# A change to a kernel

A Trainium2 kernel in Tile for eight cores. Each change is traced through the code before it is run; then its result is given, and at the end why.

## The inputs

From the reference program:

~~~python
D_MODEL = 2048
BATCH = 1
SEQ = 256
DEPTH = 1
GRID_W = 64
EPS = 1e-6
ROPE_THETA = 10000.0
DA_HEADS = 4
DA_HEAD_DIM = 128
DA_WIDTH = DA_HEADS * 2 * DA_HEAD_DIM
Q_BLOCK = 128
NA_HEADS = 8
NA_HEAD_DIM = 128
NA_WIDTH = NA_HEADS * NA_HEAD_DIM
NA_KH_MAX = 8
NA_KW = 16
D_FF = 4 * D_MODEL
N_BRANCHES = 2
IN_SPLITS = [DA_WIDTH, DA_WIDTH, DA_WIDTH, NA_WIDTH, NA_WIDTH, NA_WIDTH, N_BRANCHES * D_MODEL]
IN_COLS = sum(IN_SPLITS)
kernel_name = "hybrid_diffattn_neighattn_gated_encoder"
_drawn_inputs = setup_float32
def setup_float32(seed: int = 0) -> dict:
    key = jax.random.key(0)
    ks = jax.random.split(key, 20)
    f32 = jnp.float32
    def nrm(k, shape, scale):
        return jax.random.normal(k, shape, f32) * scale
    def gain(k, n):
        return 1.0 + 0.05 * jax.random.normal(k, (DEPTH, n), f32)
    return {
        "x": jax.random.normal(ks[0], (BATCH, SEQ, D_MODEL), f32),
        "w_in": nrm(ks[1], (DEPTH, D_MODEL, IN_COLS), D_MODEL ** -0.5),
        "w_branch_a": nrm(ks[2], (DEPTH, DA_WIDTH, D_MODEL), DA_WIDTH ** -0.5),
        "w_branch_b": nrm(ks[3], (DEPTH, NA_WIDTH, D_MODEL), NA_WIDTH ** -0.5),
        "w_out": nrm(ks[4], (DEPTH, D_MODEL, D_MODEL), D_MODEL ** -0.5),
        "norm_mix_pre": gain(ks[5], D_MODEL),
        "norm_mix_post": gain(ks[6], D_MODEL),
        "norm_mlp_pre": gain(ks[7], D_MODEL),
        "norm_mlp_post": gain(ks[8], D_MODEL),
        "lam_q1": nrm(ks[9], (DEPTH, DA_HEAD_DIM), 0.1),
        "lam_k1": nrm(ks[10], (DEPTH, DA_HEAD_DIM), 0.1),
        "lam_q2": nrm(ks[11], (DEPTH, DA_HEAD_DIM), 0.1),
        "lam_k2": nrm(ks[12], (DEPTH, DA_HEAD_DIM), 0.1),
        "subln_w": gain(ks[13], 2 * DA_HEAD_DIM),
        "na_rpb": nrm(ks[14], (DEPTH, NA_HEADS, 2 * NA_KH_MAX - 1, 2 * NA_KW - 1), 0.1),
        "w_up": nrm(ks[15], (DEPTH, D_MODEL, D_FF), D_MODEL ** -0.5),
        "w_down": nrm(ks[16], (DEPTH, D_FF, D_MODEL), D_FF ** -0.5),
    }
def setup_float32(seed=0):
    import zlib
    import numpy as np
    out = dict(_drawn_inputs(seed))
    spreads = {}
    factors = {'na_rpb': 3.514}
    for name, (base, spread) in spreads.items():
        noise = np.random.default_rng([zlib.crc32(name.encode()), seed]).standard_normal(out[name].shape)
        drawn = base * np.exp(spread * noise) if base else spread * noise
        out[name] = __import__('jax').numpy.asarray(drawn.astype(out[name].dtype))
    for name, factor in factors.items():
        out[name] = (out[name] * factor).astype(out[name].dtype)
    return out
def setup_inputs():
    return {k: jnp.asarray(v).astype(jnp.bfloat16) for k, v in setup_float32(0).items()}
~~~

## The kernel

This version passes the check below.

~~~python
import numpy as np
import ml_dtypes
import concourse.bass as bass
import concourse.tile as tile
from concourse import mybir
BF = mybir.dt.bfloat16
F32 = mybir.dt.float32
A = mybir.AluOpType
AF = mybir.ActivationFunctionType
X = mybir.AxisListType.X
ALL = ("core_a", "core_b", "hbm")
EPS = 1e-6
def input_shard_spec():
    return {
        "w_branch_a": (None, None, ALL),
        "w_branch_b": (None, None, ALL),
        "w_out": (None, None, ALL),
        "w_up": (None, None, ALL),
        "w_down": (None, ALL, None),
        "norm_mix_post": (None, ALL),
    }
def _tables():
    inv = 1.0 / (10000.0 ** (np.arange(0, 128, 2, dtype=np.float32) / 128.0))
    ang = np.arange(256, dtype=np.float32)[:, None] * inv[None, :].astype(np.float32)
    cos, sin = np.cos(ang).T, np.sin(ang).T
    rope = np.zeros((3, 128, 512), np.float32)
    rope[0, :, :256] = np.concatenate([cos, cos], 0)
    rope[0, :, 256:] = np.concatenate([-sin, sin], 0)
    rope[1, :, :256] = 1.0
    rope *= 128.0 ** -0.25
    co = np.zeros((3, 128, 16), np.float32)
    co[0, :, 0:4] = [1, 1, 0, 0]
    co[0, :, 4:8] = [0, 0, -1, -1]
    co[0, :, 8:10] = [1, 0]
    co[0, :, 10:12] = [0.8, 0.0]
    co[1, :, 0:4] = [1, 0, 0, 1]
    co[1, :, 8:10] = [0, 1]
    co[1, :, 10:12] = [0.0, 1.0]
    win = np.zeros((3, 128, 2, 64), np.float32)
    for qr in range(64):
        qc = 63 - qr
        s = min(max(qc - 8, 0), 48)
        win[1, [qr, 64 + qr], 1, :] = -1e30
        win[1, [qr, 64 + qr], 1, s:s + 16] = 0.0
        win[1, [qr, 64 + qr], 0, s:s + 16] = 1.0
    ident = np.eye(128, dtype=np.float32)
    J = np.zeros((128, 128), np.float32)
    for i in range(2):
        for q in range(64):
            J[i * 64 + 63 - q, i * 64 + q] = 1.0
    blk = (np.arange(128)[:, None] % 16 == np.arange(128)[None, :] % 16).astype(np.float32)
    typed = np.concatenate([rope, co, win.reshape(3, 128, 128)], 2).reshape(384, 656)
    return typed, np.concatenate([ident, J, blk], 1)
def kernel(tc, ins, outs):
    nc = tc.nc
    V, S, P, T, SP = nc.vector, nc.scalar, nc.gpsimd, nc.tensor, nc.sync
    bf = ml_dtypes.bfloat16
    typed_np, cb_np = _tables()
    d_ty = nc.inline_tensor(typed_np, name="t_typed")
    d_cb = nc.inline_tensor(cb_np.astype(bf), name="t_cb")
    x, out = ins["x"], outs[0]
    with tc.sbuf_pool(name="sb", bufs=1) as sb, tc.psum_pool(name="ps", bufs=1) as pp:
        def t(shape, dt=BF, name=None):
            return sb.tile(shape, dt, name=name)
        def ps(tag, shape, dt=F32, bufs=1):
            return pp.tile(shape, dt, name="p" + tag, tag=tag, bufs=bufs)
        def rot(shape, dt=F32):
            return ps("r", shape, dt, 3)
        att = [t([128, 8, 2, 128], name=f"att{h}") for h in range(2)]
        mixg = [t([128, 8, 2, 128], name=f"mixg{h}") for h in range(2)]
        st = [t([8, 128], F32, name=f"st{h}") for h in range(2)]
        ywg = att
        rs = [a[:].rearrange("p r j n -> p r (j n)") for a in mixg]
        fin = [a[:].rearrange("p r j n -> p r (j n)") for a in att]
        shared = [a[:] for g in (att, mixg, st) for a in g]
        with tc.collective(replica_groups=[list(range(8))], shared_outs=shared, sems=10) as cc, \
                tc.manual_schedule():
            sE1, sE2, sE3, sD, sF = [cc.sems[2 * i:2 * i + 2] for i in range(5)]
            rowA, rowB = t([16, 128], name="rowA"), t([20, 128], name="rowB")
            S.dma_start(out=rowA[:], in_=ins["norm_mix_pre"][0].rearrange("(c p) -> c p", p=128))
            cb = t([128, 384], name="cb")
            S.dma_start(out=cb[:], in_=d_cb[:, :])
            ident, Jm = cb[:, 0:128], cb[:, 128:256]
            S.preload_act_table(AF.Exp)
            pidA = nc.scalar.partition_id()
            ty = t([128, 656], F32, name="ty")
            S.dma_start(out=ty[:], in_=d_ty[bass.ds((pidA >> 2) * 128, 128), :])
            rope, co, win = ty[:, 0:512], ty[:, 512:528], ty[:, 528:656].rearrange("p (a b) -> p a b", a=2)
            rpb = ins["na_rpb"][0].rearrange("h a b -> (h a b)")
            hoff = (pidA & 3) * 930
            G = t([128, 2, 219], name="G")
            for i in range(2):
                base = rpb[bass.ds(hoff + (5 - i) * 31 - 48, 465 + 63 + 219)]
                S.dma_start(out=G[64 * i:64 * i + 64], in_=bass.AP(
                    base.tensor, base.offset, [[1, 64], [465, 2], [1, 219]], runtime_checks=base.runtime_checks))
            P.dma_start(out=rowB[0:16, :], in_=ins["norm_mlp_pre"][0].rearrange("(c p) -> c p", p=128))
            P.dma_start(out=rowB[16:18, :], in_=ins["subln_w"][0].rearrange("(c p) -> c p", p=128))
            P.dma_start(out=rowB[18:20, :], in_=ins["norm_mix_post"][0].rearrange("(c p) -> c p", p=128))
            lamr = t([128, 4, 128], name="lamr")
            for i, n in enumerate(("lam_q1", "lam_k1", "lam_q2", "lam_k2")):
                P.dma_start(out=lamr[:, i, :], in_=ins[n][0:1, :].to_broadcast([128, 128]))
            wpL = t([128, 256], name="wpL")
            P.dma_start(out=wpL[:], in_=ins["norm_mlp_post"][0].rearrange("(c f) -> c f", c=8).unsqueeze(1)
                        .to_broadcast([8, 16, 256]))
            big = []
            def gate(loads, inst):
                for ld in loads:
                    tc.add_manual_dep(ld.ins, inst.ins.name,
                                      mybir.DependencyInfo(mybir.DependencyClass.Sync, mybir.DependencyReason.DATA),
                                      reason="exchange first")
            def load(dst, src):
                i = SP.dma_start(out=dst, in_=src)
                if len(big) >= 5:
                    tc.add_manual_dep(i.ins, big[-5].ins.name,
                                      mybir.DependencyInfo(mybir.DependencyClass.Sync, mybir.DependencyReason.DATA),
                                      reason="bounded queue")
                big.append(i)
                return i
            xs = t([128, 2, 2048], name="xs")
            wqk = t([128, 2, 16, 256], name="wqk")
            wv = t([128, 16, 256], name="wv")
            wg = t([128, 2, 16, 256], name="wg")
            wbr = t([128, 2, 8, 256], name="wbr")
            wo = t([128, 16, 256], name="wo")
            wu = t([128, 16, 1024], name="wu")
            wd3 = t([128, 2, 2048], name="wd3")
            wdv = [wqk[:].rearrange("p b c n -> p (b c n)").rearrange("p (k n) -> p k n", k=4),
                   wv[:].rearrange("p c n -> p (c n)").rearrange("p (k n) -> p k n", k=2), wd3[:]]
            wd = [wdv[0][:, k] for k in range(4)] + [wdv[1][:, k] for k in range(2)] + [wdv[2][:, k] for k in range(2)]
            win_r = ins["w_in"][0].rearrange("(c p) n -> p c n", p=128)
            xr = x[0].rearrange("(h p) d -> p h d", p=128)
            def ld_x(i):
                load(xs[:, :, 512 * i:512 * i + 512], xr[:, :, 512 * i:512 * i + 512])
            def ld_qk(c):
                for b in range(2):
                    load(wqk[:, b, c:c + 4, :], win_r[:, c:c + 4, bass.ds(qoff + 1024 * b, 256)])
            ld_x(0)
            ld_x(1)
            pidS = nc.sync.partition_id()
            qoff = pidS * 256 + (pidS >> 2) * 2048
            ld_x(2)
            ld_x(3)
            for c in (0, 4, 8, 12):
                ld_qk(c)
            for c in range(0, 16, 4):
                load(wv[:, c:c + 4, :], win_r[:, c:c + 4, bass.ds(qoff + 2048, 256)])
            for c in range(0, 16, 4):
                for b in range(2):
                    load(wg[:, b, c:c + 4, :], win_r[:, c:c + 4, bass.ds(pidS * 256 + 6144 + 2048 * b, 256)])
            for b, n in enumerate(("w_branch_a", "w_branch_b")):
                wr = ins[n][0].rearrange("(c p) n -> p c n", p=128)
                for c in range(0, 8, 4):
                    load(wbr[:, b, c:c + 4, :], wr[:, c:c + 4, :])
            wr = ins["w_out"][0].rearrange("(c p) n -> p c n", p=128)
            for c in range(0, 16, 4):
                load(wo[:, c:c + 4, :], wr[:, c:c + 4, :])
            wr = ins["w_up"][0].rearrange("(c p) n -> p c n", p=128)
            lu = [load(wu[:, c, :], wr[:, c, :]) for c in range(16)]
            onesf = t([128, 128], F32, name="onesf")
            V.memset(onesf[:], 1.0)
            onesb = t([128, 1], name="onesb")
            V.memset(onesb[:], 1.0)
            neghalf = t([128, 2], F32, name="neghalf")
            V.memset(neghalf[:], -0.5)
            epsc = t([128, 1], F32, name="epsc")
            V.memset(epsc[:], EPS)
            identf, blkf = t([128, 128], F32, name="identf"), t([128, 128], F32, name="blkf")
            V.tensor_copy(identf[:], ident)
            V.tensor_copy(blkf[:], cb[:, 256:384])
            identf, blk = identf[:], blkf[:]
            cols = t([128, 36], F32, name="cols")
            wmix, wpre = cols[:, 0:16], cols[:, 16:32]
            def columns(row, lo, n):
                pv = rot([128, n], BF)
                T.transpose(out=pv[:], in_=row[:], identity=ident[0:n, 0:n])
                V.tensor_copy(cols[:, lo:lo + n], pv[:])
            columns(rowA, 0, 16)
            Hm = [t([128, 2, 4, 64], name=f"Hm{h}") for h in range(2)]
            for h in range(2):
                for c in range(2):
                    P.tensor_tensor(out=Hm[h][:, c], in0=_kr_ap(G[:, c, 62 * (1 - h):62 * (1 - h) + 157]),
                                    in1=win[:, 0:1, :].to_broadcast([128, 4, 64]), op=A.mult)
                P.tensor_tensor(out=Hm[h][:].rearrange("p c r k -> p (c r) k"),
                                in0=Hm[h][:].rearrange("p c r k -> p (c r) k"),
                                in1=win[:, 1:2, :].to_broadcast([128, 8, 64]), op=A.add)
            xw = t([128, 16, 256], name="xw")
            xT = t([128, 16, 256], name="xT")
            ssp = t([128, 2, 4], F32, name="ssp")
            junk = t([128, 512], F32, name="junk")
            junkv = t([128, 512], name="junkv")
            psQ, psK = ps("b0", [128, 2, 256]), ps("b1", [128, 2, 256])
            def tr(i):
                pt = rot([128, 4, 2, 128], BF)
                for k in range(4):
                    for h in range(2):
                        T.transpose(out=pt[:, k, h, :], in_=xs[:, h, (4 * i + k) * 128:(4 * i + k) * 128 + 128],
                                    identity=ident)
                pf = pt[:].rearrange("p k h n -> p k (h n)")
                V.tensor_tensor(out=xw[:, 4 * i:4 * i + 4, :], in0=pf,
                                in1=wmix[:, 4 * i:4 * i + 4].unsqueeze(2).to_broadcast([128, 4, 256]), op=A.mult)
                S.activation(xT[:, 4 * i:4 * i + 4, :], pf, AF.Copy)
                S.activation(junk[:], xs[:, 0, 512 * i:512 * i + 512], AF.Square, accum_out=ssp[:, 0, i:i + 1])
                xp = xs[:, 1, 512 * i:512 * i + 512]
                V.scalar_tensor_tensor(out=junkv[:], in0=xp, scalar=1.0, in1=xp, op0=A.mult, op1=A.mult,
                                       accum_out=ssp[:, 1, i:i + 1])
            def qk(g):
                for b, pb in enumerate((psQ, psK)):
                    for c in range(4 * g, 4 * g + 4):
                        for j in range(2):
                            T.matmul(pb[:, j, :], lhsT=wqk[:, b, c, 128 * j:128 * j + 128], rhs=xw[:, c, :],
                                     start=(c == 0 and j == 0), stop=(c == 15), skip_group_check=True)
            for i in range(4):
                tr(i)
            qk(0)
            ssx = t([128, 2], F32, name="ssx")
            rstd = t([128, 2], F32, name="rstd")
            V.tensor_reduce(ssx[:], ssp[:], axis=X, op=A.add)
            V.tensor_scalar(ssx[:], ssx[:], 1.0 / 2048, EPS, op0=A.mult, op1=A.add)
            P.tensor_tensor(out=rstd[:], in0=ssx[:], in1=neghalf[:], op=A.pow)
            dg = t([128, 2, 128], F32, name="dg")
            for h in range(2):
                V.tensor_scalar(dg[:, h, :], identf, rstd[:, h:h + 1], None, op0=A.mult)
            qk(1)
            prb = rot([128, 256])
            for h in range(2):
                T.matmul(prb[:, 128 * h:128 * h + 128], lhsT=onesf[:], rhs=dg[:, h, :], start=(h == 0), stop=True,
                         skip_group_check=True)
            rbc = t([128, 256], F32, name="rbc")
            S.activation(rbc[:], prb[:], AF.Copy)
            rp = t([128, 2, 256], name="rp")
            V.tensor_tensor(out=rp[:], in0=rope.rearrange("p (a n) -> p a n", a=2),
                            in1=rbc[:].unsqueeze(1).to_broadcast([128, 2, 256]), op=A.mult)
            qk(2)
            columns(rowB, 16, 20)
            lamp = t([128, 2, 128], F32, name="lamp")
            lam4 = t([128, 8], F32, name="lam4")
            V.tensor_tensor(out=lamp[:], in0=lamr[:].rearrange("p (a b) n -> p a b n", b=2)[:, :, 0, :],
                            in1=lamr[:].rearrange("p (a b) n -> p a b n", b=2)[:, :, 1, :], op=A.mult)
            V.tensor_reduce(lam4[:, 0:2], lamp[:], axis=X, op=A.add)
            S.activation(lam4[:, 2:4], lam4[:, 0:2], AF.Exp)
            V.tensor_tensor(out=lam4[:, 4:5], in0=lam4[:, 2:3], in1=lam4[:, 3:4], op=A.subtract)
            V.tensor_scalar(lam4[:, 5:6], lam4[:, 4:5], 0.2, None, op0=A.add)
            coef = t([128, 4], F32, name="coef")
            V.scalar_tensor_tensor(out=coef[:], in0=co[:, 4:8], scalar=lam4[:, 5:6], in1=co[:, 0:4],
                                   op0=A.mult, op1=A.add)
            colw = t([128, 2], F32, name="colw")
            V.tensor_scalar(colw[:], cols[:, 32:34], co[:, 10:11], co[:, 11:12], op0=A.mult, op1=A.add)
            wph = t([128, 2], F32, name="wph")
            V.tensor_scalar(wph[:], cols[:, 34:36], 0.5, None, op0=A.mult)
            vco = t([128, 2, 2, 2], F32, name="vco")
            for h in range(2):
                V.tensor_scalar(vco[:, :, h, :], coef[:].rearrange("p (c j) -> p c j", c=2), rstd[:, h:h + 1], None,
                                op0=A.mult)
            qk(3)
            qk_s = []
            for b, pb in enumerate((psQ, psK)):
                sw = t([128, 2, 256], name=f"sw{b}")
                S.activation(sw[0:64], pb[64:128], AF.Copy)
                S.activation(sw[64:128], pb[0:64], AF.Copy)
                t1 = t([128, 2, 256], name="rt1")
                t2 = t([128, 2, 256], name="rt2")
                o = t([128, 2, 256], name=f"qkT{b}")
                V.tensor_tensor(out=t1[:], in0=pb[:], in1=rp[:, 0:1, :].to_broadcast([128, 2, 256]), op=A.mult)
                V.tensor_tensor(out=t2[:], in0=sw[:], in1=rp[:, 1:2, :].to_broadcast([128, 2, 256]), op=A.mult)
                V.tensor_tensor(out=o[:], in0=t1[:], in1=t2[:], op=A.add)
                qk_s.append(o)
            qT, kT = qk_s
            psV = ps("b2", [128, 2, 256])
            for c in range(16):
                for h in range(2):
                    T.matmul(psV[:, h, :], lhsT=xw[:, c, 128 * h:128 * h + 128], rhs=wv[:, c, :],
                             start=(c == 0 and h == 0), stop=(c == 15), skip_group_check=True)
            vs = t([128, 2, 2, 256], name="vs")
            def vevac():
                for c in range(2):
                    V.tensor_tensor(out=vs[:, c].rearrange("p h (j n) -> p (h j) n", j=2),
                                    in0=psV[:].rearrange("p h (j n) -> p (h j) n", j=2),
                                    in1=vco[:, c].rearrange("p h j -> p (h j)").unsqueeze(2)
                                    .to_broadcast([128, 4, 128]), op=A.mult)
            wr = ins["w_down"][0].rearrange("(c p) n -> p c n", p=128)
            ldn = []
            for hh in range(2):
                for c in range(8):
                    ldn.append(load(wd[c][:, 1024 * hh:1024 * hh + 1024], wr[:, c, 1024 * hh:1024 * hh + 1024]))
            psG = [ps("b3", [128, 2, 2, 128]), ps("b4", [128, 2, 2, 128])]
            gt = [t([128, 2, 2, 128], name=f"gt{h}") for h in range(2)]
            def gates(h, lo, hi):
                for c in range(lo, hi):
                    for b in range(2):
                        for d in range(2):
                            T.matmul(psG[h][:, b, d, :], lhsT=wg[:, b, c, 128 * d:128 * d + 128],
                                     rhs=xw[:, c, 128 * h:128 * h + 128], start=(c == 0 and b == 0 and d == 0),
                                     stop=(c == 15), skip_group_check=True)
                if hi == 16:
                    gz = t([128, 4, 128], name=f"gz{h}")
                    V.tensor_tensor(out=gz[:], in0=psG[h][:].rearrange("p b d n -> p (b d) n"),
                                    in1=rbc[:, 128 * h:128 * h + 128].unsqueeze(1).to_broadcast([128, 4, 128]),
                                    op=A.mult)
                    S.activation(gt[h][:].rearrange("p b d n -> p (b d) n"), gz[:], AF.Tanh, scale=0.5)
            nms, pes, pns, ptss, ob = [[None, None] for _ in range(5)]
            def scores(h):
                s = rot([128, 2, 256])
                T.matmul(s[:].rearrange("p c k -> p (c k)"), lhsT=Jm, rhs=Hm[h][:].rearrange("p c r k -> p (c r k)"),
                         start=True, stop=False, skip_group_check=True)
                for c in range(2):
                    T.matmul(s[:, c, :], lhsT=qT[:, c, 128 * h:128 * h + 128], rhs=kT[:, c, :],
                             start=False, stop=True, skip_group_check=True)
                nm = nms[h] = t([128, 6], F32, name=f"nm{h}")
                V.tensor_reduce(nm[:, 0:2], s[:], axis=X, op=A.max, negate=True)
                pe = pes[h] = t([128, 2, 256], name=f"pe{h}")
                for c in range(2):
                    S.activation(pe[:, c, :], s[:, c, :], AF.Exp, bias=nm[:, c:c + 1], accum_out=nm[:, 2 + c:3 + c])
            def softmax(h):
                nm = nms[h]
                V.reciprocal(nm[:, 4:6], nm[:, 2:4])
                pn = pns[h] = t([128, 2, 256], name=f"pn{h}")
                for c in range(2):
                    V.tensor_scalar(pn[:, c, :], pes[h][:, c, :], nm[:, 4 + c:5 + c], None, op0=A.mult)
            def ptr(h):
                pt = rot([128, 2, 2, 128], BF)
                for c in range(2):
                    for k in range(2):
                        T.transpose(out=pt[:, c, k, :], in_=pns[h][:, c, 128 * k:128 * k + 128], identity=ident)
                ptss[h] = t([128, 2, 2, 128], name=f"pts{h}")
                S.activation(ptss[h][:], pt[:], AF.Copy)
            def pv_(h):
                o = rot([128, 256])
                for c in range(2):
                    for k in range(2):
                        T.matmul(o[:], lhsT=ptss[h][:, c, k, :], rhs=vs[:, c, k, :], start=(c == 0 and k == 0),
                                 stop=(c == 1 and k == 1))
                sm = t([128, 4], F32, name=f"sm{h}")
                S.activation(junk[:, 0:256], o[:], AF.Square, accum_out=sm[:, 0:1])
                V.tensor_scalar(sm[:, 1:2], sm[:, 0:1], 1.0 / 256, EPS, op0=A.mult, op1=A.add)
                P.tensor_tensor(out=sm[:, 2:3], in0=sm[:, 1:2], in1=neghalf[:, 0:1], op=A.pow)
                V.tensor_scalar(sm[:, 3:4], sm[:, 2:3], co[:, 8:9], co[:, 9:10], op0=A.mult, op1=A.add)
                b = ob[h] = t([128, 256], name=f"ob{h}")
                V.tensor_scalar(b[:], o[:], sm[:, 3:4], None, op0=A.mult)
            att_s = [t([128, 2, 128], name=f"atts{h}") for h in range(2)]
            def oT(h):
                pt = rot([128, 2, 128], BF)
                for j in range(2):
                    T.transpose(out=pt[:, j, :], in_=ob[h][:, 128 * j:128 * j + 128], identity=ident)
                for j in range(2):
                    i = V.tensor_scalar(att_s[h][:, j, :], pt[:, j, :], colw[:, j:j + 1], None, op0=A.mult)
                gate((lu[8:9], lu[9:12])[h], i)
                inc = cc.remote_dma_broadcast_einops(att[h][:], att_s[h][:], remote_sem=sE1[h],
                                                     repeat="R p j f -> S p R j f")
                cc.wait_inc(sE1[h], inc, acquire=[att[h][:]])
            mix_s = [t([128, 2, 128], name=f"mixs{h}") for h in range(2)]
            def mixed(h):
                pm = ps(f"b{h}", [128, 2, 2, 128])
                n = 0
                for r in range(4):
                    for j in range(2):
                        for b in range(2):
                            for d in range(2):
                                T.matmul(pm[:, b, d, :], lhsT=wbr[:, b, 2 * r + j, 128 * d:128 * d + 128],
                                         rhs=att[h][:, 4 * b + r, j, :], start=(n == 0), stop=(r == 3 and j == 1),
                                         skip_group_check=True)
                                n += 1
                m = t([128, 2, 2, 128], F32, name=f"mx{h}")
                V.scalar_tensor_tensor(out=m[:], in0=gt[h][:], scalar=1.0, in1=pm[:], op0=A.add, op1=A.mult)
                i = V.tensor_tensor(out=mix_s[h][:], in0=m[:, 0], in1=m[:, 1], op=A.add)
                gate((lu[12:14], lu[14:16])[h], i)
                inc = cc.remote_dma_broadcast_einops(mixg[h][:], mix_s[h][:], remote_sem=sE2[h],
                                                     repeat="R p j f -> S p R j f")
                cc.wait_inc(sE2[h], inc, acquire=[mixg[h][:]])
            yw_s = [t([128, 2, 128], name=f"yws{h}") for h in range(2)]
            st_s = [t([1, 128], F32, name=f"sts{h}") for h in range(2)]
            ysq = [t([128, 2, 128], name=f"ysq{h}") for h in range(2)]
            def yproj(h):
                py = ps("b2", [128, 2, 128]) if h == 0 else rot([128, 2, 128])
                for k in range(16):
                    for e in range(2):
                        T.matmul(py[:, e, :], lhsT=wo[:, k, 128 * e:128 * e + 128], rhs=mixg[h][:, k // 2, k % 2, :],
                                 start=(k == 0 and e == 0), stop=(k == 15), skip_group_check=True)
                S.activation(ysq[h][:], py[:], AF.Square, scale=0.5)
                for e in range(2):
                    V.tensor_scalar(yw_s[h][:, e, :], py[:, e, :], wph[:, e:e + 1], None, op0=A.mult)
            def ystat(h):
                pst = rot([1, 128])
                for e in range(2):
                    T.matmul(pst[:], lhsT=onesb[:], rhs=ysq[h][:, e, :], start=(e == 0), stop=(e == 1))
                i = S.activation(st_s[h][:], pst[:], AF.Copy)
                gate((ldn[0:1], ldn[1:2])[h], i)
                inc = cc.remote_dma_broadcast_einops(ywg[h][:], yw_s[h][:], remote_sem=sE3[h],
                                                     repeat="R p j f -> S p R j f")
                inc2 = cc.remote_dma_broadcast_einops(st[h][:], st_s[h][:], remote_sem=sE3[h],
                                                      repeat="R p f -> S (R p) f")
                cc.wait_inc(sE3[h], inc + inc2, acquire=[ywg[h][:], st[h][:]])
            x1T = [xs[:, h].rearrange("p (c n) -> p c n", c=16) for h in range(2)]
            hT = [xw[:, :, 128 * h:128 * h + 128] for h in range(2)]
            uT = [t([128, 8, 128], name=f"uT{h}") for h in range(2)]
            lng = [t([128, 2], F32, name=f"lng{h}") for h in range(2)]
            x1L = [t([128, 256], name=f"x1L{h}") for h in range(2)]
            def res1(h):
                pr = rot([128, 128])
                T.matmul(pr[:], lhsT=onesf[0:8, :], rhs=st[h][:], start=True, stop=True)
                l1 = t([128, 128], F32, name=f"l1{h}")
                r1 = t([128, 128], name=f"r1{h}")
                S.activation(l1[:], pr[:], AF.Ln, scale=1.0 / 2048, bias=epsc[:, 0:1])
                S.activation(r1[:], l1[:], AF.Exp, scale=-0.5)
                yv = ywg[h][:].rearrange("p r j n -> p (r j) n")
                for lo, hi in ((0, 2), (2, 4), (4, 8), (8, 12), (12, 16)):
                    s, n = slice(lo, hi), hi - lo
                    tmp = sb.tile([128, 4, 128], BF, name="x1t", bufs=3)
                    V.tensor_tensor(out=tmp[:, 0:n], in0=yv[:, s, :],
                                    in1=r1[:].unsqueeze(1).to_broadcast([128, n, 128]), op=A.mult)
                    V.tensor_tensor(out=x1T[h][:, s, :], in0=tmp[:, 0:n], in1=xT[:, s, 128 * h:128 * h + 128],
                                    op=A.add)
                    for k in range(lo, hi):
                        S.activation(hT[h][:, k, :], x1T[h][:, k, :], AF.Copy, scale=wpre[:, k:k + 1])
            pu = [None, None]
            def up(h, lo, hi):
                if lo == 0:
                    pu[h] = [ps(f"b{(3, 0)[h] + i}", [128, 4, 128]) for i in range(2)]
                for k in range(lo, hi):
                    for f in range(8):
                        T.matmul(pu[h][f // 4][:, f % 4, :], lhsT=wu[:, k, 128 * f:128 * f + 128],
                                 rhs=hT[h][:, k, :], start=(k == 0 and f % 4 == 0), stop=(k == 15),
                                 skip_group_check=True)
            def act(h):
                ur = t([128, 8, 128], name="ur")
                for i in range(2):
                    s = slice(4 * i, 4 * i + 4)
                    S.activation(ur[:, s, :], pu[h][i][:], AF.Relu)
                    V.tensor_tensor(out=uT[h][:, s, :], in0=ur[:, s, :], in1=ur[:, s, :], op=A.mult)
            pidV = nc.vector.partition_id()
            xo2 = [t([128, 2, 8, 16], name=f"xo2{h}") for h in range(2)]
            gsq = [t([128, 2], F32, name=f"gsq{h}") for h in range(2)]
            def own_a(h):
                xo = t([128, 16, 16], name=f"xo{h}")
                V.tensor_copy(xo[:], x1T[h][:, :, bass.ds(pidV * 16, 16)])
                V.tensor_copy(xo2[h][:], xo[:].rearrange("p (c i) t -> p i c t", i=2))
            def own_b(h):
                px = ps("b2", [128, 256], BF)
                for i in range(2):
                    T.transpose(out=px[:, 128 * i:128 * i + 128], in_=xo2[h][:, i].rearrange("p c t -> p (c t)"),
                                identity=ident)
                S.activation(x1L[h][:], px[:], AF.Copy)
                S.activation(junk[:, 0:256], x1L[h][:], AF.Square, accum_out=gsq[h][:, 0:1])
            def own_c(h):
                sq = gsq[h]
                pg = ps("b2", [128, 1])
                T.matmul(pg[:], lhsT=blk, rhs=sq[:, 0:1], start=True, stop=True)
                S.activation(sq[:, 1:2], pg[:], AF.Ln, scale=1.0 / 2048, bias=epsc[:, 0:1])
                V.tensor_scalar(lng[h][:, 0:1], sq[:, 1:2], -1.0, None, op0=A.mult)
                S.activation(lng[h][:, 1:2], lng[h][:, 0:1], AF.Exp, scale=2.0)
                V.tensor_scalar(lng[h][:, 1:2], lng[h][:, 1:2], 1.0 / 2048, None, op0=A.mult)
            tot = [0, 0]
            def down(h, j):
                pd = rot([128, 2, 256])
                for k in range(8):
                    T.matmul(pd[:].rearrange("p c f -> p (c f)"), lhsT=uT[h][:, k, :],
                             rhs=wd[k][:, 512 * j:512 * j + 512], start=(k == 0), stop=(k == 7))
                ds_ = sb.tile([128, 2, 256], BF, name="ds", bufs=4)
                (V.tensor_copy if j % 2 else lambda o, i: S.activation(o, i, AF.Copy))(ds_[:], pd[:])
                tot[h] += cc.remote_dma_broadcast_einops(rs[h][32 * j:32 * j + 32], ds_[:], remote_sem=sD[h],
                                                         rearrange="R (S t) c f -> S (c t) R f")
                if j == 3:
                    cc.wait_inc(sD[h], tot[h], acquire=[mixg[h][:]])
            ov = out[0].rearrange("(h r t) (c f) -> h (t c) r f", h=2, r=8, c=8)
            fst = [None, None]
            def final_a(h):
                pz = ps("b2", [128, 256])
                for r in range(8):
                    T.matmul(pz[:], lhsT=ident, rhs=rs[h][:, r, :], start=(r == 0), stop=(r == 7))
                sq = t([128, 4], F32, name=f"fsq{h}")
                S.activation(junk[:, 0:256], pz[:], AF.Square, accum_out=sq[:, 0:1])
                zw = t([128, 256], F32, name=f"zw{h}")
                V.tensor_tensor(out=zw[:], in0=pz[:], in1=wpL[:], op=A.mult)
                fst[h] = sq, zw
            def final_b(h):
                sq, zw = fst[h]
                pg = ps("b2", [128, 1])
                T.matmul(pg[:], lhsT=blk, rhs=sq[:, 0:1], start=True, stop=True)
                S.activation(sq[:, 1:2], pg[:], AF.Ln, scale=lng[h][:, 1:2], bias=epsc[:, 0:1])
                S.activation(sq[:, 2:3], sq[:, 1:2], AF.Exp, scale=-0.5, bias=lng[h][:, 0:1])
                fo = t([128, 256], name=f"fo{h}")
                V.scalar_tensor_tensor(out=fo[:], in0=zw[:], scalar=sq[:, 2:3], in1=x1L[h][:], op0=A.mult, op1=A.add)
                inc = cc.remote_dma_broadcast_einops(fin[h], fo[:], remote_sem=sF[h],
                                                     repeat="R (c t) f -> S (t c) R f", sizes={"c": 8})
                cc.wait_inc(sF[h], inc, acquire=[att[h][:]])
                SP.dma_start(out=ov[h], in_=fin[h])
            scores(0)
            scores(1)
            vevac()
            softmax(0)
            softmax(1)
            gates(0, 0, 8)
            ptr(0)
            gates(0, 8, 10)
            ptr(1)
            pv_(0)
            gates(0, 10, 12)
            pv_(1)
            gates(0, 12, 14)
            oT(0)
            gates(0, 14, 15)
            oT(1)
            gates(0, 15, 16)
            gates(1, 0, 8)
            mixed(0)
            gates(1, 8, 16)
            S.preload_act_table_set("natural_log_exp_and_others")
            mixed(1)
            yproj(0)
            ystat(0)
            yproj(1)
            ystat(1)
            res1(0)
            res1(1)
            up(0, 0, 16)
            act(0)
            own_a(0)
            up(1, 0, 8)
            own_b(0)
            own_a(1)
            up(1, 8, 16)
            act(1)
            own_c(0)
            down(0, 0)
            own_b(1)
            down(0, 1)
            own_c(1)
            down(0, 2)
            down(0, 3)
            down(1, 0)
            down(1, 1)
            final_a(0)
            down(1, 2)
            final_b(0)
            down(1, 3)
            final_a(1)
            final_b(1)
def _kr_ap(v):
    return bass.AP(v.tensor, v.offset, [list(v.ap[0]), [31, 4], [1, 64]])
~~~

## The check

Each version is built for the chip and then run in the instruction-level simulator with its race detector on. The run must end, and the outputs must be finite and agree with the reference within bounds. A version can fail by a data race, a semaphore race, a deadlock, NaN or inf, wrong values, a read of memory that it has not written, or a refusal by the build. The simulator fills memory that was never written with NaN and refuses most reads of bytes that still belong to an earlier tile. Tile gives a tile its slot at its first write; tiles of one tag take their slots in the order in which the code first writes them, while other ready work may be reordered; a deadlock over slots is found when the kernel is built. The race detector takes semaphore waits and drains, with what follows from them, as order. Queue order serves between TensorE's matmuls and transposes, except in the row-tile case below; on another engine it does not order a compute instruction's write after an earlier compute instruction's read, whatever the distance. It also counts as data races, when nothing orders them, two engines on one PSUM bank and 32-partition quadrant, reads included; two matmuls from different row tiles of one tiling mode into one bank and quadrant; and two Pool instructions in which different Q7 cores both read or both write the same 16 partitions, the cores being counted from each operand's start partition. A wait on an engine's compute instruction covers its earlier compute instructions. Most reads of SBUF or PSUM bytes last written under another tensor's name are refused, padding included.

## Change 1, to the kernel above

~~~diff
--- before.py
+++ after.py
@@ -175,14 +175,6 @@
                 T.transpose(out=pv[:], in_=row[:], identity=ident[0:n, 0:n])
                 V.tensor_copy(cols[:, lo:lo + n], pv[:])
             columns(rowA, 0, 16)
-            Hm = [t([128, 2, 4, 64], name=f"Hm{h}") for h in range(2)]
-            for h in range(2):
-                for c in range(2):
-                    P.tensor_tensor(out=Hm[h][:, c], in0=_kr_ap(G[:, c, 62 * (1 - h):62 * (1 - h) + 157]),
-                                    in1=win[:, 0:1, :].to_broadcast([128, 4, 64]), op=A.mult)
-                P.tensor_tensor(out=Hm[h][:].rearrange("p c r k -> p (c r) k"),
-                                in0=Hm[h][:].rearrange("p c r k -> p (c r) k"),
-                                in1=win[:, 1:2, :].to_broadcast([128, 8, 64]), op=A.add)
             xw = t([128, 16, 256], name="xw")
             xT = t([128, 16, 256], name="xT")
             ssp = t([128, 2, 4], F32, name="ssp")
@@ -203,15 +195,16 @@
                 xp = xs[:, 1, 512 * i:512 * i + 512]
                 V.scalar_tensor_tensor(out=junkv[:], in0=xp, scalar=1.0, in1=xp, op0=A.mult, op1=A.mult,
                                        accum_out=ssp[:, 1, i:i + 1])
-            def qk(g):
-                for b, pb in enumerate((psQ, psK)):
-                    for c in range(4 * g, 4 * g + 4):
-                        for j in range(2):
-                            T.matmul(pb[:, j, :], lhsT=wqk[:, b, c, 128 * j:128 * j + 128], rhs=xw[:, c, :],
-                                     start=(c == 0 and j == 0), stop=(c == 15), skip_group_check=True)
+            def qk(g, b):
+                pb = (psQ, psK)[b]
+                for c in range(4 * g, 4 * g + 4):
+                    for j in range(2):
+                        T.matmul(pb[:, j, :], lhsT=wqk[:, b, c, 128 * j:128 * j + 128], rhs=xw[:, c, :],
+                                 start=(c == 0 and j == 0), stop=(c == 15), skip_group_check=True)
             for i in range(4):
                 tr(i)
-            qk(0)
+            qk(0, 0)
+            qk(0, 1)
             ssx = t([128, 2], F32, name="ssx")
             rstd = t([128, 2], F32, name="rstd")
             V.tensor_reduce(ssx[:], ssp[:], axis=X, op=A.add)
@@ -220,17 +213,16 @@
             dg = t([128, 2, 128], F32, name="dg")
             for h in range(2):
                 V.tensor_scalar(dg[:, h, :], identf, rstd[:, h:h + 1], None, op0=A.mult)
-            qk(1)
-            prb = rot([128, 256])
+            Hm = [t([128, 2, 4, 64], name=f"Hm{h}") for h in range(2)]
             for h in range(2):
-                T.matmul(prb[:, 128 * h:128 * h + 128], lhsT=onesf[:], rhs=dg[:, h, :], start=(h == 0), stop=True,
-                         skip_group_check=True)
-            rbc = t([128, 256], F32, name="rbc")
-            S.activation(rbc[:], prb[:], AF.Copy)
-            rp = t([128, 2, 256], name="rp")
-            V.tensor_tensor(out=rp[:], in0=rope.rearrange("p (a n) -> p a n", a=2),
-                            in1=rbc[:].unsqueeze(1).to_broadcast([128, 2, 256]), op=A.mult)
-            qk(2)
+                for c in range(2):
+                    P.tensor_tensor(out=Hm[h][:, c], in0=_kr_ap(G[:, c, 62 * (1 - h):62 * (1 - h) + 157]),
+                                    in1=win[:, 0:1, :].to_broadcast([128, 4, 64]), op=A.mult)
+                P.tensor_tensor(out=Hm[h][:].rearrange("p c r k -> p (c r) k"),
+                                in0=Hm[h][:].rearrange("p c r k -> p (c r) k"),
+                                in1=win[:, 1:2, :].to_broadcast([128, 8, 64]), op=A.add)
+            qk(1, 0)
+            qk(1, 1)
             columns(rowB, 16, 20)
             lamp = t([128, 2, 128], F32, name="lamp")
             lam4 = t([128, 8], F32, name="lam4")
@@ -243,15 +235,27 @@
             coef = t([128, 4], F32, name="coef")
             V.scalar_tensor_tensor(out=coef[:], in0=co[:, 4:8], scalar=lam4[:, 5:6], in1=co[:, 0:4],
                                    op0=A.mult, op1=A.add)
+            vco = t([128, 2, 2, 2], F32, name="vco")
+            for h in range(2):
+                V.tensor_scalar(vco[:, :, h, :], coef[:].rearrange("p (c j) -> p c j", c=2), rstd[:, h:h + 1], None,
+                                op0=A.mult)
             colw = t([128, 2], F32, name="colw")
             V.tensor_scalar(colw[:], cols[:, 32:34], co[:, 10:11], co[:, 11:12], op0=A.mult, op1=A.add)
             wph = t([128, 2], F32, name="wph")
             V.tensor_scalar(wph[:], cols[:, 34:36], 0.5, None, op0=A.mult)
-            vco = t([128, 2, 2, 2], F32, name="vco")
+            qk(2, 0)
+            qk(2, 1)
+            qk(3, 0)
+            prb = rot([128, 256])
             for h in range(2):
-                V.tensor_scalar(vco[:, :, h, :], coef[:].rearrange("p (c j) -> p c j", c=2), rstd[:, h:h + 1], None,
-                                op0=A.mult)
-            qk(3)
+                T.matmul(prb[:, 128 * h:128 * h + 128], lhsT=onesf[:], rhs=dg[:, h, :], start=(h == 0), stop=True,
+                         skip_group_check=True)
+            rbc = t([128, 256], F32, name="rbc")
+            S.activation(rbc[:], prb[:], AF.Copy)
+            rp = t([128, 2, 256], name="rp")
+            V.tensor_tensor(out=rp[:], in0=rope.rearrange("p (a n) -> p a n", a=2),
+                            in1=prb[:].unsqueeze(1).to_broadcast([128, 2, 256]), op=A.mult)
+            qk(3, 1)
             qk_s = []
             for b, pb in enumerate((psQ, psK)):
                 sw = t([128, 2, 256], name=f"sw{b}")
@@ -266,22 +270,23 @@
                 qk_s.append(o)
             qT, kT = qk_s
             psV = ps("b2", [128, 2, 256])
-            for c in range(16):
-                for h in range(2):
-                    T.matmul(psV[:, h, :], lhsT=xw[:, c, 128 * h:128 * h + 128], rhs=wv[:, c, :],
-                             start=(c == 0 and h == 0), stop=(c == 15), skip_group_check=True)
+            def vproj(lo, hi):
+                for c in range(lo, hi):
+                    for h in range(2):
+                        T.matmul(psV[:, h, :], lhsT=xw[:, c, 128 * h:128 * h + 128], rhs=wv[:, c, :],
+                                 start=(c == 0 and h == 0), stop=(c == 15), skip_group_check=True)
             vs = t([128, 2, 2, 256], name="vs")
-            def vevac():
-                for c in range(2):
+            def vevac(c):
+                if c:
                     V.tensor_tensor(out=vs[:, c].rearrange("p h (j n) -> p (h j) n", j=2),
                                     in0=psV[:].rearrange("p h (j n) -> p (h j) n", j=2),
                                     in1=vco[:, c].rearrange("p h j -> p (h j)").unsqueeze(2)
                                     .to_broadcast([128, 4, 128]), op=A.mult)
-            wr = ins["w_down"][0].rearrange("(c p) n -> p c n", p=128)
-            ldn = []
-            for hh in range(2):
-                for c in range(8):
-                    ldn.append(load(wd[c][:, 1024 * hh:1024 * hh + 1024], wr[:, c, 1024 * hh:1024 * hh + 1024]))
+                else:
+                    for h in range(2):
+                        for j in range(2):
+                            S.activation(vs[:, c, h, 128 * j:128 * j + 128], psV[:, h, 128 * j:128 * j + 128], AF.Copy,
+                                         scale=vco[:, c, h, j:j + 1])
             psG = [ps("b3", [128, 2, 2, 128]), ps("b4", [128, 2, 2, 128])]
             gt = [t([128, 2, 2, 128], name=f"gt{h}") for h in range(2)]
             def gates(h, lo, hi):
@@ -297,7 +302,7 @@
                                     in1=rbc[:, 128 * h:128 * h + 128].unsqueeze(1).to_broadcast([128, 4, 128]),
                                     op=A.mult)
                     S.activation(gt[h][:].rearrange("p b d n -> p (b d) n"), gz[:], AF.Tanh, scale=0.5)
-            nms, pes, pns, ptss, ob = [[None, None] for _ in range(5)]
+            nms, pes, pns, ptss, ob, sms = [[None, None] for _ in range(6)]
             def scores(h):
                 s = rot([128, 2, 256])
                 T.matmul(s[:].rearrange("p c k -> p (c k)"), lhsT=Jm, rhs=Hm[h][:].rearrange("p c r k -> p (c r k)"),
@@ -306,9 +311,9 @@
                     T.matmul(s[:, c, :], lhsT=qT[:, c, 128 * h:128 * h + 128], rhs=kT[:, c, :],
                              start=False, stop=True, skip_group_check=True)
                 nm = nms[h] = t([128, 6], F32, name=f"nm{h}")
-                V.tensor_reduce(nm[:, 0:2], s[:], axis=X, op=A.max, negate=True)
                 pe = pes[h] = t([128, 2, 256], name=f"pe{h}")
                 for c in range(2):
+                    V.tensor_reduce(nm[:, c:c + 1], s[:, c], axis=X, op=A.max, negate=True)
                     S.activation(pe[:, c, :], s[:, c, :], AF.Exp, bias=nm[:, c:c + 1], accum_out=nm[:, 2 + c:3 + c])
             def softmax(h):
                 nm = nms[h]
@@ -329,21 +334,25 @@
                     for k in range(2):
                         T.matmul(o[:], lhsT=ptss[h][:, c, k, :], rhs=vs[:, c, k, :], start=(c == 0 and k == 0),
                                  stop=(c == 1 and k == 1))
-                sm = t([128, 4], F32, name=f"sm{h}")
+                sm = sms[h] = t([128, 4], F32, name=f"sm{h}")
                 S.activation(junk[:, 0:256], o[:], AF.Square, accum_out=sm[:, 0:1])
+                ob[h] = t([128, 256], name=f"ob{h}")
+                V.tensor_copy(ob[h][:], o[:])
                 V.tensor_scalar(sm[:, 1:2], sm[:, 0:1], 1.0 / 256, EPS, op0=A.mult, op1=A.add)
                 P.tensor_tensor(out=sm[:, 2:3], in0=sm[:, 1:2], in1=neghalf[:, 0:1], op=A.pow)
-                V.tensor_scalar(sm[:, 3:4], sm[:, 2:3], co[:, 8:9], co[:, 9:10], op0=A.mult, op1=A.add)
-                b = ob[h] = t([128, 256], name=f"ob{h}")
-                V.tensor_scalar(b[:], o[:], sm[:, 3:4], None, op0=A.mult)
             att_s = [t([128, 2, 128], name=f"atts{h}") for h in range(2)]
             def oT(h):
-                pt = rot([128, 2, 128], BF)
+                sm = sms[h]
+                V.tensor_scalar(sm[:, 3:4], sm[:, 2:3], co[:, 8:9], co[:, 9:10], op0=A.mult, op1=A.add)
+                df = t([128, 128], name=f"df{h}")
+                V.tensor_scalar(df[:], ident, sm[:, 3:4], None, op0=A.mult)
+                pt = rot([128, 2, 128])
                 for j in range(2):
-                    T.transpose(out=pt[:, j, :], in_=ob[h][:, 128 * j:128 * j + 128], identity=ident)
-                for j in range(2):
-                    i = V.tensor_scalar(att_s[h][:, j, :], pt[:, j, :], colw[:, j:j + 1], None, op0=A.mult)
-                gate((lu[8:9], lu[9:12])[h], i)
+                    T.matmul(pt[:, j, :], lhsT=ob[h][:, 128 * j:128 * j + 128], rhs=df[:], start=(j == 0), stop=True,
+                             skip_group_check=True)
+                V.tensor_scalar(att_s[h][:, 0, :], pt[:, 0, :], colw[:, 0:1], None, op0=A.mult)
+                i = V.tensor_scalar(att_s[h][:, 1, :], pt[:, 1, :], colw[:, 1:2], None, op0=A.mult)
+                gate((lu[4:5], lu[5:9])[h], i)
                 inc = cc.remote_dma_broadcast_einops(att[h][:], att_s[h][:], remote_sem=sE1[h],
                                                      repeat="R p j f -> S p R j f")
                 cc.wait_inc(sE1[h], inc, acquire=[att[h][:]])
@@ -359,10 +368,10 @@
                                          rhs=att[h][:, 4 * b + r, j, :], start=(n == 0), stop=(r == 3 and j == 1),
                                          skip_group_check=True)
                                 n += 1
-                m = t([128, 2, 2, 128], F32, name=f"mx{h}")
+                m = t([128, 2, 2, 128], name=f"mx{h}")
                 V.scalar_tensor_tensor(out=m[:], in0=gt[h][:], scalar=1.0, in1=pm[:], op0=A.add, op1=A.mult)
                 i = V.tensor_tensor(out=mix_s[h][:], in0=m[:, 0], in1=m[:, 1], op=A.add)
-                gate((lu[12:14], lu[14:16])[h], i)
+                gate((lu[9:12], [])[h], i)
                 inc = cc.remote_dma_broadcast_einops(mixg[h][:], mix_s[h][:], remote_sem=sE2[h],
                                                      repeat="R p j f -> S p R j f")
                 cc.wait_inc(sE2[h], inc, acquire=[mixg[h][:]])
@@ -383,7 +392,7 @@
                 for e in range(2):
                     T.matmul(pst[:], lhsT=onesb[:], rhs=ysq[h][:, e, :], start=(e == 0), stop=(e == 1))
                 i = S.activation(st_s[h][:], pst[:], AF.Copy)
-                gate((ldn[0:1], ldn[1:2])[h], i)
+                gate((lu[12:13], lu[14:15])[h], i)
                 inc = cc.remote_dma_broadcast_einops(ywg[h][:], yw_s[h][:], remote_sem=sE3[h],
                                                      repeat="R p j f -> S p R j f")
                 inc2 = cc.remote_dma_broadcast_einops(st[h][:], st_s[h][:], remote_sem=sE3[h],
@@ -483,23 +492,31 @@
                                                      repeat="R (c t) f -> S (t c) R f", sizes={"c": 8})
                 cc.wait_inc(sF[h], inc, acquire=[att[h][:]])
                 SP.dma_start(out=ov[h], in_=fin[h])
+            vproj(0, 12)
             scores(0)
             scores(1)
-            vevac()
+            vproj(12, 16)
+            wr = ins["w_down"][0].rearrange("(c p) n -> p c n", p=128)
+            ldn = []
+            for hh in range(2):
+                for c in range(8):
+                    ldn.append(load(wd[c][:, 1024 * hh:1024 * hh + 1024], wr[:, c, 1024 * hh:1024 * hh + 1024]))
+            vevac(0)
             softmax(0)
+            vevac(1)
             softmax(1)
-            gates(0, 0, 8)
+            gates(0, 0, 4)
             ptr(0)
-            gates(0, 8, 10)
+            gates(0, 4, 6)
             ptr(1)
             pv_(0)
-            gates(0, 10, 12)
+            gates(0, 6, 8)
             pv_(1)
+            gates(0, 8, 12)
+            oT(0)
             gates(0, 12, 14)
-            oT(0)
-            gates(0, 14, 15)
             oT(1)
-            gates(0, 15, 16)
+            gates(0, 14, 16)
             gates(1, 0, 8)
             mixed(0)
             gates(1, 8, 16)
@@ -510,8 +527,9 @@
             yproj(1)
             ystat(1)
             res1(0)
+            up(0, 0, 4)
             res1(1)
-            up(0, 0, 16)
+            up(0, 4, 16)
             act(0)
             own_a(0)
             up(1, 0, 8)
~~~

### Trace

**Step 1. Hunks in order.**
- `Hm` leaves its place after `columns(rowA, 0, 16)`. It touches Pool work, `G`, `win` and `Hm`.
- `qk(g)` becomes `qk(g, b)`, touching `psQ`/`psK` (tags b0, b1).
- `Hm` reappears after `dg`. `prb`, `rbc` and `rp` leave their place after `qk(1)`.
- `vco` moves up. The `prb` group lands between `qk(3, 0)` and `qk(3, 1)`, and `rp` reads `prb` (tag r) instead of `rbc`.
- V projection becomes `vproj(lo, hi)` (tag b2). `vevac(c)` uses ScalarE for c=0. The `ldn` loads move to the call list.
- `scores` reduces per component. `sms` is added.
- `pv_` copies raw `o` into `ob`. `oT` scales through the diagonal `df` in a matmul, and `pt` becomes F32.
- Gates change to `lu[4:5]`, `lu[5:9]`, `lu[9:12]`, `[]`, `lu[12:13]` and `lu[14:15]`. `mx` becomes bf16.
- The call list is reordered, and `up(0, …)` is split around `res1(1)`.

**Step 2. Does the Hm move lose an order?** `P.tensor_tensor(out=Hm[h][:, c], in0=_kr_ap(G...` now follows the Pool `pow`. Its first reader is `rhs=Hm[h]` in `scores`, still later. The in-place add reads the partitions the multiply wrote, all starting at partition 0, so each Q7 core reads only its own partitions. Tile tracks the same named tile. Closed.

**Step 3. Are all qk trips present?** The calls are (0,0), (0,1), (1,0), (1,1), (2,0), (2,1), (3,0), (3,1), so each bank sees c=0..15 once. In each bank `start` is set at c=0, j=0 only; at j=0 it clears the bank's bits. At j=1, c=0 the columns find clear bits and overwrite, then c=1..15 add. `prb` sits in a tag-r bank, so its `start=(h == 0)` clears nothing in `psK`. The Trainium skill's PSUM page limits the clear to the one bank written.

**Step 4. The new `prb` reader.** `S.activation(rbc[:], prb[:], AF.Copy)` and the VectorE `rp` with `in1=prb[:].unsqueeze(1)` read one bank. Is this a collision? Both accesses are on one tile, and Tile serializes same-bank pairs of two engines within a tensor. Operands: `in0` is `rope` in SBUF, so only one tensor input is in PSUM, which is legal. Shapes are [128,2,256] on both sides. `rbc` still has its writer before `gates`. `dg` waits for `rstd` from Pool, and no Pool work before it waits on TensorE.

**Step 5. `vco`, `coef`, `colw` order.** `coef` is written, then `vco` reads `coef` and `rstd`, both earlier. `colw` reads `cols[:, 32:34]`, written by `columns(rowB, 16, 20)` above it. Closed.

**Step 6. vproj and vevac.** `vproj(0, 12)` and `vproj(12, 16)` cover c=0..15. `scores` between them writes tag r only, so the b2 bits survive. For c=0 ScalarE writes `vs[:, 0, h, 128j:...]` with `scale=vco[:, c, h, j:j+1]`, a [128,1] fp32 pointer. The old form multiplied row (h j) by `vco[c, h, j]`, the same product. AF.Copy with a pointer scale also appears as `scale=wpre[:, k:k + 1]`. All eight blocks of `vs` are written: four for c=0 by S, four for c=1 by V. The two engines share `psV`'s bank, and the tracker orders them within the tile.

**Step 7. `ldn` placement.** `wd[0..3]` are views of `wqk` and `wd[4..5]` of `wv`. The loads are traced after `vproj(12, 16)`, so the last reads of `wqk` (qk) and `wv` (vproj c=15) precede them in the code and the overwrite waits. If they had stayed where they were, `vproj` would have read w_down; moved, they do not. No later line needs `ldn` before its definition: `ystat`'s gate now names `lu`.

**Step 8. Do the gates form a cycle?** In `load`, the first argument of `add_manual_dep` is the waiter, so gated loads wait for the instruction. SP issues in order:
- `lu[4]` waits for `oT(0)`, and `lu[5..8]` for `oT(1)`.
- `lu[9..11]` wait for `mixed(0)`.
- `lu[12]` waits for `ystat(0)`, and `lu[14]` for `ystat(1)`.

What do these need from SP? `oT` needs x, wqk, wv; `mixed` needs wg, wbr; `ystat` needs wo. All of those are queued before `lu[0]`. The first user of `wu` is `up(0, 0, 4)`, after `ystat(1)`, and it needs only `lu[0..3]`, ungated. `up(0, 4, 16)` needs `lu[4..15]`, whose gates are all earlier in TensorE order. The `big[-5]` waits point backwards. `ldn` then needs only PE reads long done. No cycle. Which queue carries the remote sends is not printed; the exchanges and their code order do not change.

**Step 9. Tag r, three slots.** First writes run rowA, tr×4, rowB, `prb`, s0, s1, ptr0, ptr1, o0, o1, oT0, oT1, pst0, py1, and so on.
- ptr0 takes `prb`'s slot: its readers `rbc`, `rp` are before `scores`.
- o0 needs s1's exps, o1 needs ptr0's copy, and oT0 needs ptr1's copy.
- oT1 needs o0's Square and `V.tensor_copy(ob[h][:], o[:])`, both issued inside `pv_(0)`.

Every release precedes its claim, with no circular wait.

**Step 10. scores per component.** V reduces c=0, S does exp c=0, V reduces c=1, S does exp c=1. The bank alternates, and the tracker orders the pairs. `nm[:, c:c + 1]` is written before it serves as bias. `nm[:, 4:6]` reads `nm[:, 2:4]` after both accumulations.

**Step 11. Is the new oT the same mathematics?** `pt[d, q'] = Σ_q ob[q, d]·df[q, q']`, and `df` is the identity times `sm[:, 3:4]`, giving `ob[q', d]·sm3[q']`. Before, scaling came first and then the transpose, which is equal. On cores 4–7 `co[:, 8:10]` is [0, 1], so `sm3` is 1. Rounding `sm3` to bf16 adds about 2^-9 relative, like other roundings here. Operands are bf16, the output fp32 [128,2,128] is 1 KiB, one bank; j=1 overwrites with bits cleared at j=0. `sms[h]` is filled in `pv_(h)` before `oT(h)`. `S` Square and `V` copy of `o` share a tile and are ordered.

**Step 12. Remaining places.** `mx` in bf16 feeds one add, not an accumulation chain. Gate ranges 0–4–6–8–12–14–16 are complete, and hi == 16 fires once per h. `up(0, 0, 4)` allocates `pu[0]` on b3, b4 after both `gz` reads; `up(0, 4, 16)` keeps it. `res1(1)`'s `pr` in tag r does not disturb those banks. Remote reuse of `att` and `mixg` still follows the same E1/E2/E3 chain. SBUF gains 512 B for `df` and loses 2 KiB on `mx`.

**Step 13. Weighing.** No fault was found. The riskiest new accesses are the `ldn` overwrite of `wv`/`wqk`, closed by its place after `vproj(12, 16)`, and the `lu` gates, closed by `up(0, 0, 4)` being the first reader of `wu`. The remaining doubt is the extra bf16 rounding and the unseen send queue. The forecast is a pass.

Verdict before the run: it passes the check (chance of passing: 88 in 100).

### Result

The version passed the check.

## Why change 1 passed

A near version deadlocked:

~~~text
concourse.bass_interp.DeadlockException: Deadlock detected!
Core 0, ins I-180, InstDMACopy from kernel.py::112 deadlocked waiting for instruction I-591, InstTensorScalarPtr from kernel.py::359 to complete in instruction I-180
Core 0, ins I-181, InstDMACopy from kernel.py::112 deadlocked waiting for instruction I-609, InstTensorScalarPtr from kernel.py::359 to complete in instruction I-181
Core 0, ins I-181, InstDMACopy from kernel.py::112 deadlocked waiting for instruction I-180, InstDMACopy from kernel.py::112 to start in instruction I-181
[cut]
~~~

From that version to this one:

~~~diff
--- before.py
+++ after.py
@@ -288,9 +288,4 @@
                             S.activation(vs[:, c, h, 128 * j:128 * j + 128], psV[:, h, 128 * j:128 * j + 128], AF.Copy,
                                          scale=vco[:, c, h, j:j + 1])
-            wr = ins["w_down"][0].rearrange("(c p) n -> p c n", p=128)
-            ldn = []
-            for hh in range(2):
-                for c in range(8):
-                    ldn.append(load(wd[c][:, 1024 * hh:1024 * hh + 1024], wr[:, c, 1024 * hh:1024 * hh + 1024]))
             psG = [ps("b3", [128, 2, 2, 128]), ps("b4", [128, 2, 2, 128])]
             gt = [t([128, 2, 2, 128], name=f"gt{h}") for h in range(2)]
@@ -502,4 +497,9 @@
             scores(1)
             vproj(12, 16)
+            wr = ins["w_down"][0].rearrange("(c p) n -> p c n", p=128)
+            ldn = []
+            for hh in range(2):
+                for c in range(8):
+                    ldn.append(load(wd[c][:, 1024 * hh:1024 * hh + 1024], wr[:, c, 1024 * hh:1024 * hh + 1024]))
             vevac(0)
             softmax(0)
~~~

The riskiest place is the reuse of `wv` and `wqk` as `w_down` space: `wd[0]` to `wd[3]` are views of `wqk`, `wd[4]` and `wd[5]` of `wv`. The change turns the V projection into a function called late, so the `ldn` loads must also be traced late. They stand after `vproj(12, 16)`, the last read of `wv`, so the reads they must wait for need nothing gated.

The near version traced those loads where `vproj` was only defined. Every `vproj` read of `wv` then followed the `ldn` writes and had to wait for them. The loads go out on SP behind `lu[4:5]` and `lu[5:9]`, which `gate` holds for `oT(0)` and `oT(1)`. `oT` needs `pv_`, which needs `vs`, `psV` and so `vproj`: a cycle.

The message shows the gated half. I-180 and I-181, likely `lu[4]` and `lu[5]`, wait for I-591 and I-609, likely the last `tensor_scalar` of each `oT`; I-181 also waits for I-180 to start. The printed part does not show the `vproj` link; the moved lines supply it.

The deciding rule is Tile's dependency tracking, which follows traced order: a load traced before a read feeds that read. The kernel before the change ran the projection inline above the loads.

On a chip. No chip run of this version is shown, and a pass in the simulator leaves that open.

The trace in hindsight. The forecast was right. Steps 7 and 8 decided it: the overwrite is traced after the last `vproj`, and each gate's instruction needs only loads queued before `lu[0]`.

Step 7 is false in "If they had stayed where they were, `vproj` would have read w_down". The near version deadlocked: `vproj` would wait for loads that sit on SP behind `lu[4]`, which waits for `oT(0)`. Step 8 had that gate but did not join it to step 7's hypothetical. Its "earlier in TensorE order" is also inexact: the gate instructions run on VectorE and ScalarE, and what holds is that they are traced before `up(0, 4, 16)` and need none of its results. Step 11's "about 2^-9" is low as a bound, since rounding to bf16 can cost up to 2^-8 relative.

The slot order of step 9, the gate slices of step 8 and the 512 B and 2 KiB of step 12 recount correctly. The result settles the extra bf16 rounding for these inputs. Step 8 left the queue of the remote sends open as not printed; the pass shows no fault from it in the simulator.

To carry over. When a projection becomes a function called later, check that loads overwriting its weight buffer are still traced after its last call, and follow their queue to any gate that waits on that projection's results.
